# Start-up of the first projection: splitting the activations into high and low parts across ScalarE and VectorE

A Trainium2 kernel in raw Bass, reviewed for correctness before it was run.

## The reference

~~~python
import jax, jax.numpy as jnp
from jax import lax
import numpy as np
D_MODEL = 2048
BATCH = 1
SEQ = 256
DEPTH = 1
D_MIX = D_MODEL
D_CONV = D_MIX // 2
CONV_HEADS = 16
D_POOL = D_MIX - D_CONV
POOL_WINDOWS = (2, 4, 8, 16)
N_POOL_GROUPS = len(POOL_WINDOWS)
POOL_GROUP_DIM = D_POOL // N_POOL_GROUPS
CONV_WIDTH = 3
D_IN_PROJ = 3 * D_CONV + D_POOL
D_FF = 4 * D_MODEL
EPS = 1e-6
kernel_name = "hybrid_shortconv_pool_sqrelu_trunk"
def _rmsnorm(x, g):
    xf = x.astype(jnp.float32)
    r = lax.rsqrt(jnp.mean(xf * xf, axis=-1, keepdims=True) + EPS)
    return (xf * r).astype(x.dtype) * g
def _short_conv_mixer(b, c, xt, conv_w):
    u = c * xt
    s = u.shape[1]
    u_pad = jnp.pad(u, ((0, 0), (CONV_WIDTH - 1, 0), (0, 0)))
    conv = conv_w[0] * u_pad[:, 0:s] + conv_w[1] * u_pad[:, 1:s + 1] + conv_w[2] * u_pad[:, 2:s + 2]
    return b * conv
def _pool_mixer(v, pool_w, pool_scale):
    bsz, s, _ = v.shape
    vg = v.reshape(bsz, s, N_POOL_GROUPS, POOL_GROUP_DIM)
    csum = jnp.cumsum(vg.astype(jnp.float32), axis=1)
    pos = jnp.arange(s, dtype=jnp.float32)
    outs = []
    for g, w in enumerate(POOL_WINDOWS):
        cs = csum[:, :, g]
        lagged = jnp.pad(cs[:, :s - w], ((0, 0), (w, 0), (0, 0)))
        count = jnp.minimum(pos + 1.0, float(w))[None, :, None]
        mean = (cs - lagged) / count
        outs.append(mean.astype(v.dtype) - vg[:, :, g])
    d = jnp.stack(outs, axis=2)
    y = jnp.einsum('bsgc,gcd->bsgd', d, pool_w).reshape(bsz, s, D_POOL)
    return y * pool_scale
def setup_inputs(seed: int = 0) -> dict:
    key = jax.random.key(seed)
    ks = jax.random.split(key, 12)
    f32 = jnp.float32
    x = jax.random.normal(ks[0], (BATCH, SEQ, D_MODEL), f32)
    w_in = jax.random.normal(ks[1], (DEPTH, D_MODEL, D_IN_PROJ), f32) * D_MODEL ** -0.5
    conv_w = jax.random.normal(ks[2], (DEPTH, CONV_WIDTH, D_CONV), f32) * CONV_WIDTH ** -0.5
    pool_w = jax.random.normal(ks[3], (DEPTH, N_POOL_GROUPS, POOL_GROUP_DIM, POOL_GROUP_DIM), f32) * POOL_GROUP_DIM ** -0.5
    pool_scale = 1.0 + 0.1 * jax.random.normal(ks[4], (DEPTH, D_POOL), f32)
    w_out = jax.random.normal(ks[5], (DEPTH, D_MIX, D_MODEL), f32) * D_MIX ** -0.5
    norm_mix = 1.0 + 0.05 * jax.random.normal(ks[6], (DEPTH, D_MODEL), f32)
    norm_mlp = 1.0 + 0.05 * jax.random.normal(ks[7], (DEPTH, D_MODEL), f32)
    w_up = jax.random.normal(ks[8], (DEPTH, D_MODEL, D_FF), f32) * D_MODEL ** -0.5
    w_down = jax.random.normal(ks[9], (DEPTH, D_FF, D_MODEL), f32) * D_FF ** -0.5
    norm_final = 1.0 + 0.05 * jax.random.normal(ks[10], (D_MODEL,), f32)
    return {"x": x, "w_in": w_in, "conv_w": conv_w, "pool_w": pool_w, "pool_scale": pool_scale,
            "w_out": w_out, "norm_mix": norm_mix, "norm_mlp": norm_mlp, "w_up": w_up,
            "w_down": w_down, "norm_final": norm_final}
def reference(x, w_in, conv_w, pool_w, pool_scale, w_out, norm_mix, norm_mlp, w_up, w_down, norm_final):
    for l in range(DEPTH):
        h = _rmsnorm(x, norm_mix[l])
        proj = jnp.einsum('bsd,de->bse', h, w_in[l])
        b = proj[..., 0:D_CONV]
        c = proj[..., D_CONV:2 * D_CONV]
        xt = proj[..., 2 * D_CONV:3 * D_CONV]
        v = proj[..., 3 * D_CONV:]
        y_conv = _short_conv_mixer(b, c, xt, conv_w[l])
        y_pool = _pool_mixer(v, pool_w[l], pool_scale[l])
        y = jnp.concatenate([y_conv, y_pool], axis=-1)
        x = x + jnp.einsum('bse,ed->bsd', y, w_out[l])
        h = _rmsnorm(x, norm_mlp[l])
        u = jax.nn.relu(jnp.einsum('bsd,df->bsf', h, w_up[l]))
        x = x + jnp.einsum('bsf,fd->bsd', u * u, w_down[l])
    return _rmsnorm(x, norm_final)
_drawn_inputs = setup_inputs
def setup_inputs(seed=0):
    import zlib
    import numpy as np
    out = dict(_drawn_inputs(seed))
    spreads = {}
    factors = {}
    for name, (base, spread) in spreads.items():
        noise = np.random.default_rng([zlib.crc32(name.encode()), seed]).standard_normal(out[name].shape)
        drawn = base * np.exp(spread * noise) if base else spread * noise
        out[name] = __import__('jax').numpy.asarray(drawn.astype(out[name].dtype))
    for name, factor in factors.items():
        out[name] = (out[name] * factor).astype(out[name].dtype)
    return out
~~~

## The kernel before

This version passed the check below.

Parts that the change does not touch are left out, as marked.

~~~python
import concourse.bass as bass
from concourse import mybir
from contextlib import ExitStack
import numpy as np
D = 2048
S = 256
P = 128
D_CONV = D_POOL = D // 2
WINDOWS = (2, 4, 8, 16)
GROUP = D_POOL // len(WINDOWS)
D_FF = 4 * D
EPS = 1e-6
KT = D // P
NT = 4
BLOCK_COLS = NT * P
CHUNKS = 4
CK = KT // CHUNKS
CHUNK_W = CK * BLOCK_COLS
IN_BLOCKS = (3 * D_CONV + D_POOL) // BLOCK_COLS
OUT_BLOCKS = D // BLOCK_COLS
FIRST_OUT = IN_BLOCKS
W_UP = FIRST_OUT + OUT_BLOCKS
UPS = D_FF // BLOCK_COLS
LEAD = 2
SEVENS = UPS - 1
SLICES = UPS // 2
OUT_UNITS = 2
OUT_ITEMS = 22
FIRST_UP = FIRST_OUT + 6
SKIPPED = CHUNKS * FIRST_UP - CHUNKS * FIRST_OUT - OUT_ITEMS
FIRST_ITEM = CHUNKS * FIRST_UP
PLAINS = 4
PLAIN_OF = ((0, 0), (1, 0), (0, 1), (1, 1))
PLAIN_RAW = (0, 1, 0, 0)
PLAIN_BANK = (0, 2)
# ... lines 36 to 49 left out
ITEM = {name: FIRST_ITEM + i for i, name in enumerate(item_order())}
# ... lines 51 to 54 left out
OUT = {name: CHUNKS * FIRST_OUT + i for i, name in enumerate(out_order())}
S7, A11, N6, S5, A12, N3, A22, A21 = range(8)
QUADS = 7
POOL_JOBS = 2
HALVES = S // P
IN_CROSSES = IN_BLOCKS + POOL_JOBS
POOL_AFTER = 6
PAD = max(WINDOWS) // 2
EDGE = max(WINDOWS)
G_MIX, G_MLP = 0, KT
GAINS = 2 * KT
CONV_W = 2 * KT
POOL_SCALE = CONV_W + 3 * (KT // 2)
EDGE_INV = POOL_SCALE + KT // 2
IDENT = EDGE_INV + len(WINDOWS) * EDGE
PARAMS = IDENT + P
X_GROUPS = ((1, 2), (2, 4), (4, 8), (8, 12), (12, KT))
WARM_UP = 10
def turn(n):
    return n if isinstance(n, int) and n < POOL_AFTER else n + POOL_JOBS
def build(nc, x_t, x_rows, w_stream, w_quads, pool_w, params, g_final, out):
    F32, F32R = mybir.dt.float32, mybir.dt.float32r
    ALU, ACT = mybir.AluOpType, mybir.ActivationFunctionType
    ctx = ExitStack()
    with ctx:
        def sb(name, shape, dt=F32):
            return ctx.enter_context(nc.sbuf_tensor(name, shape, dt))
        def sem(name):
            return ctx.enter_context(nc.semaphore(name))
# ... lines 84 to 86 left out
        x = sb("x", [P, HALVES, D])
        act_a = sb("act_a", [P, KT, 2 * S], F32R)
        act_b = sb("act_b", [P, KT, 2 * S], F32R)
        mix_mem = sb("mix_mem", [P, (KT // 2) * (PAD + S) + (KT // 2) * (2 + S)])
# ... lines 91 to 99 left out
        ps = ctx.enter_context(nc.psum_tensor("ps", [P, 2 * NT, 2 * S], F32))
# ... lines 101 to 122 left out
        pool_lo = act_b[:, 12:16, :]
        params_loaded = sem("params_loaded")
        consts_loaded = sem("consts_loaded")
        pool_w_loaded = sem("pool_w_loaded")
# ... lines 127 to 135 left out
        summed = sem("summed")
        x_hi_ready = sem("x_hi_ready")
        x_lo_ready = sem("x_lo_ready")
        act_hi_ready = sem("act_hi_ready")
# ... lines 140 to 242 left out
        def lo(a, k0, k1):
            return a[:, k0:k1, S:2 * S]
        def col(c):
            return prm[:, c:c + 1]
        def x_tile(k):
            return x_feat[:, k, :] if k else first[:, 0:S]
        def x_group(k):
# ... lines 250 to 410 left out
        def _(pe):
# ... lines 412 to 428 left out
            def pair(bank, weights_hi, weights_lo, act, first, last):
# ... lines 430 to 434 left out
                return mm
            def gemm_block(n, src, half, acts_before=None, norm=None, norm_after=0,
                           before_pool=False, turn_after=None):
                if not (isinstance(n, int) and n < 2):
                    pe.wait_ge(summed, n - 1 if before_pool else turn(n) - 1)
                for c in range(CHUNKS):
                    if acts_before is not None:
                        pe.wait_ge(act_ready, acts_before + (c + 1))
                    pe.wait_ge(hi_ready, 4 * n + (c + 1))
                    hi_of_chunk(src, c, half)
                    if norm is not None and c == norm_after // CK:
                        pe.wait_ge(summed, turn(n))
                        spread_norm(norm)
                    pe.wait_ge(lo_ready, 4 * n + (c + 1))
                    lo_of_chunk(src, c, half).then_inc(chunk_used, 1)
                    if turn_after is not None and c == 0:
                        turn_x(turn_after)
            def spread_norm(r):
# ... lines 453 to 483 left out
            for k in range(KT):
# ... lines 485 to 490 left out
                for nt in range(NT):
                    at = BLOCK_COLS * (k % CK) + P * nt
                    by_hi(nt, w_hi[:, c, at:at + P], act_a[:, k, :], k == 0)
                if is_last(k):
                    pe.wait_ge(lo_ready, c + 1)
                else:
                    pe.wait_ge(piece_lo, k - c + 1)
                for nt in range(NT):
                    at = BLOCK_COLS * (k % CK) + P * nt
                    mm = by_lo(nt, w_lo[:, c, at:at + P], act_a[:, k, :], k == KT - 1)
                if is_last(k):
                    mm.then_inc(chunk_used, 1)
            pe.wait_ge(consts_set, 2)
            gemm_block(1, act_a, 1, norm=0, norm_after=11)
            pe.wait_ge(inv_rms_ready, 1)
            with pe.Fori(1, POOL_AFTER // 2) as i:
                gemm_block(2 * i, act_a, 0, before_pool=True)
                gemm_block(2 * i + 1, act_a, 1, before_pool=True)
            pe.wait_ge(pool_w_ready, 1)
            for j in range(POOL_JOBS):
                pool_job(j)
            gemm_block(6, act_a, 0)
            gemm_block(7, act_a, 1)
            def weights_of(of, g, k):
                return of[:, g % 4, BLOCK_COLS * k:BLOCK_COLS * (k + 1)]
# ... lines 516 to 539 left out
            def out_plain(which, o):
# ... lines 541 to 546 left out
                for k in range(CK):
                    for at in (0, S):
                        for t in range(HALVES):
                            pe.matmul(ps[:, bank + t, :], act_a[:, tile + k, at + P * t:at + P * (t + 1)],
                                      weights_of(w_hi, g, k), start=not second and k == 0 and at == 0,
                                      stop=False)
                pe.wait_ge(lo_ready, g + 1)
                for k in range(CK):
                    for t in range(HALVES):
                        mm = pe.matmul(ps[:, bank + t, :], act_a[:, tile + k, P * t:P * (t + 1)],
                                       weights_of(w_lo, g, k), start=False,
                                       stop=second and k == CK - 1)
# ... lines 559 to 590 left out
            def lead_block(t):
                for c in range(CHUNKS):
# ... lines 593 to 595 left out
                    pe.wait_ge(hi_ready, g + 1)
                    hi_of_chunk(act_a, c, t)
                    if t == 1 and c == 1:
                        pe.wait_ge(summed, turn(W_UP) + 1)
                        spread_norm(1)
                    pe.wait_ge(lo_ready, g + 1)
                    lo_of_chunk(act_a, c, t).then_inc(chunk_used, 1)
                    if t == 0 and c < 2:
                        turn_x(2 + c)
# ... lines 605 to 608 left out
            def up_chunk(t, c):
# ... lines 610 to 613 left out
                for k in range(CK):
                    for nt in range(NT):
                        at = BLOCK_COLS * k + P * nt
                        by_hi(nt, w_hi[:, g % 4, at:at + P], act_a[:, CK * c + k, :],
                              c == 0 and k == 0)
                pe.wait_ge(lo_ready, g + 1)
                for k in range(CK):
                    for nt in range(NT):
                        at = BLOCK_COLS * k + P * nt
                        mm = by_lo(nt, w_lo[:, g % 4, at:at + P], act_a[:, CK * c + k, :],
                                   c == CHUNKS - 1 and k == CK - 1)
                mm.then_inc(chunk_used, 1)
# ... lines 626 to 667 left out
                pe.wait_ge(hi_ready, g + 1)
                for k in range(CK):
                    for at in (0, P):
                        for t in halves:
                            pe.matmul(ps[:, bank + t, :], quads[:, of_half[t], k, at:at + P],
                                      weights_of(w_hi, g, k), start=k2 == 0 and k == 0 and at == 0,
                                      stop=False)
                pe.wait_ge(lo_ready, g + 1)
                for k in range(CK):
                    for t in halves:
                        mm = pe.matmul(ps[:, bank + t, :], quads[:, of_half[t], k, 0:P],
                                       weights_of(w_lo, g, k), start=False,
                                       stop=k2 == 1 and k == CK - 1)
                if done:
                    mm.then_inc(chunk_used, 1)
                return mm
            d, last_slice = SEVENS - 1, SLICES - 1
            pe.wait_ge(quad_ready, quad_count(last_slice, A21))
            pe.wait_ge(summed, turn(W_UP) + UPS)
            plain(0, range(HALVES), True)
            pe.wait_ge(folded, fold_count(d - 1, "n3_b22"))
            term("a11_b11", d, A11, NT, True)
            pe.wait_ge(quad_ready, quad_count(last_slice, A22))
            plain(1, range(HALVES), True)
            pe.wait_ge(folded, fold_count(d, "a11_b11"))
            term("n6_t2", d, N6, NT, False)
            plain(2, range(HALVES), True)
            pe.wait_ge(folded, fold_count(d, "n6_t2"))
            term("s5_t1", d, S5, NT, False)
            term("a12_b21", d, A12, NT + 3, True)
            pe.wait_ge(folded, fold_count(d, "s5_t1"))
            term("n3_b22", d, N3, NT, False)
            plain(3, (0,), True)
            term("a22_t4", d, A22, bank_b(d), False)
            plain(3, (1,), False).then_inc(half_done, 1)
        @block.scalar
        def _(act):
            act.dma_start(first[:, 0:S + GAINS], params[:, 0:S + GAINS]).then_inc(params_loaded, 16)
            def split(n, c):
                act.wait_ge(raw_loaded[c], 16 * n + 16)
                if not (isinstance(n, int) and n == 0):
                    act.wait_ge(chunk_used, 4 * n + (c - 3))
                act.activation(w_hi[:, c, :], w_raw[:, c, :], ACT.Copy).then_inc(hi_ready, 1)
            def take_cross(t, parity):
                if not (isinstance(t, int) and t == 0):
                    act.wait_ge(summed, t)
                act.activation(cross[:, :, :], bank_halves(parity, 1), ACT.Copy).then_inc(cross_ready, 1)
            def take_block(n, parity):
                act.wait_ge(chunk_used, 4 * n + 4)
                take_cross(turn(n), parity)
            def section(n, parity):
                for c in range(CHUNKS - 1):
                    split(n, c)
                take_block(n - 1, parity)
                split(n, CHUNKS - 1)
            def square_half(t, j, count):
                act.wait_ge(ssq_ready, count - HALVES)
                act.activation(junk(count % 2), x[:, t, BLOCK_COLS * j:BLOCK_COLS * (j + 1)],
                               ACT.Square, accum_out=ssq[:, t, j:j + 1]).then_inc(ssq_ready, 1)
            def square_rows(j, before):
                for t in range(HALVES):
                    square_half(t, j, before + t + 1)
            def root(r, t0, t1):
                act.wait_ge(mean_ready, r + 1)
                act.activation(tok_root[:, t0:t1], tok_mean[:, t0:t1], ACT.Sqrt)\
                   .then_inc(root_ready, 1)
            def take_spread(r):
                act.wait_ge(spread, r + 1)
                act.activation(inv_rms[:, :], ps[:, 0, 0:S], ACT.Copy).then_inc(inv_rms_ready, 1)
            act.wait_ge(consts_set, 1)
            act.activation(tok_root[:, 0:1], ones[:, 0:1], ACT.Sqrt)
            act.wait_ge(params_loaded, 16)
            for k in range(KT):
                for i in x_group(k):
                    act.wait_ge(x_loaded[i], 16)
                act.activation(act_a[:, k, 0:S], x_tile(k), ACT.Copy, scale=col(G_MIX + k))\
                   .then_inc(x_hi_ready, 1)
                act.wait_ge(raw_loaded[k // CK] if is_last(k) else piece_loaded[k], 16)
                act.activation(w_hi[:, k // CK, piece(k)], w_raw[:, k // CK, piece(k)], ACT.Copy)\
                   .then_inc(hi_ready if is_last(k) else piece_hi, 1)
            act.wait_ge(x_lo_ready, KT)
            act.dma_start(pool_raw, pool_w[:, :]).then_inc(pool_w_loaded, 16)
            split(1, 0)
            split(1, 1)
            take_block(0, 0)
            for t in range(HALVES):
                act.wait_ge(x_rows_loaded[t], 16)
                act.activation(junk_wide(t), x[:, t, :], ACT.Square, accum_out=ssq[:, t, 0:1])\
                   .then_inc(ssq_ready, 1)
            root(0, 0, HALVES)
            split(1, 2)
            split(1, 3)
            def diff(g):
                act.wait_ge(diff_ready, g + 1)
                act.activation(hi(act_b, 2 * g, 2 * g + 2), win[:, g % 2, :, PAD:PAD + S], ACT.Copy)\
                   .then_inc(diff_hi, 1)
            split(2, 0)
            take_spread(0)
            act.wait_ge(pool_w_loaded, 16)
            act.activation(pool_hi, pool_raw.rearrange("p (g w) -> p g w", g=4), ACT.Copy)\
               .then_inc(pool_hi_ready, 1)
            split(2, 1)
            split(2, 2)
            diff(0)
            take_block(1, 1)
            split(2, 3)
            diff(1)
            split(3, 0)
            split(3, 1)
            diff(2)
            split(3, 2)
            take_block(2, 0)
            split(3, 3)
            section(4, 1)
            diff(3)
            section(5, 0)
            for c in range(CHUNKS - 1):
                split(6, c)
            take_block(5, 1)
            act.wait_ge(consts_loaded, 16)
            for j in range(POOL_JOBS):
                act.wait_ge(pool_done, j + 1)
                take_cross(POOL_AFTER + j, j)
                act.wait_ge(summed, POOL_AFTER + j + 1)
                for i in range(NT):
                    mm = act.activation(act_b[:, NT * j + i, 0:S], val[:, i, :], ACT.Copy,
                                        scale=col(POOL_SCALE + NT * j + i))
                mm.then_inc(act_hi_ready, 1)
                for i in range(NT):
                    mm = act.activation((held, cross)[j][:, i, :], val[:, i, :], ACT.Copy,
                                        scale=col(POOL_SCALE + NT * j + i))
                mm.then_inc(pool_scaled, 1)
                if j == 0:
                    split(6, CHUNKS - 1)
            def hi_of(g, raw, inc=1):
                act.wait_ge(chunk_used, g - 3)
                act.activation(w_hi[:, g % 4, :], raw, ACT.Copy).then_inc(hi_ready, inc)
            def combo_split(nth, src):
                act.wait_ge(combo_ready, nth + 1)
                act.activation(quad_hi_of(combos[nth]), src, ACT.Copy).then_inc(combo_hi, 1)
            def conv_hi(j):
                act.wait_ge(value_ready, j + 1)
                act.wait_ge(chunk_used, CHUNKS * (FIRST_OUT - 1) + 3 + j)
                act.activation(hi(act_a, 2 * CK + CK * j, 3 * CK + CK * j), val[:, :, :], ACT.Copy)\
                   .then_inc(act_hi_ready, 1)
            def out_hi(which, o):
                g = OUT[which, o]
                slot, nth = {"a_n0": (0, 0), "b_n0": (0, 1), "a_n1": (1, 0), "b_n1": (1, 1),
                             "a11_b11": (2, 0), "a12_b21": (3, 0), "n3_b22": (3, 1)}[which]
                act.wait_ge(raw_loaded[slot], 16 * out_raws(slot, o, nth))
                last = which == "b_n1" and o == OUT_UNITS - 1
                hi_of(g, w_raw[:, slot, :], 1 + (SKIPPED if last else 0))
# ... lines 820 to 823 left out
            def turned_hi(j):
                act.wait_ge(turned, j + 1)
                for i in range(NT):
                    a = act.activation(act_a[:, NT * j + i, 0:S], turned_tile(j, i), ACT.Copy,
                                       scale=col(G_MLP + NT * j + i))
                a.then_inc(act_hi_ready, 1)
            def lead_hi(t, c):
# ... lines 831 to 891 left out
            def take_up(t):
# ... lines 893 to 896 left out
                banks = bank_halves(1 if t == 1 else 0, 1)
                act.activation(cross[:, :, :], banks, ACT.Copy).then_inc(cross_ready, 1)
            def square_up(t):
                act.wait_ge(value_ready, 2 + t + 1)
                to = up_values(t)
                act.activation(to[:, :, :], to[:, :, :], ACT.Square).then_inc(squared, 1)
            def quad_hi(s, g, src, used_by=None):
                if s and used_by:
                    act.wait_ge(chunk_used, ITEM[used_by, 2 * s - 1] + 1)
                act.activation(quad_hi_of(g), src, ACT.Copy).then_inc(quad_hi_ready, 1)
            for c in range(CHUNKS):
                lead_hi(1, c)
# ... lines 909 to 1006 left out
            def scale_rows(t):
                act.wait_ge(r_ready, 2 + t + 1)
                act.wait_ge(x_times_g, 2 + t)
                for j in (2, 0):
                    xj = x[:, t, BLOCK_COLS * j:BLOCK_COLS * (j + 1)]
                    act.activation(xj, xj, ACT.Copy, scale=r_tok[:, t:t + 1]).then_inc(out_by_act, 1)
            act.wait_ge(folded, fold_count(d, "a22_t4"))
            square_half(1, 0, before + 7)
            scale_rows(0)
            act.wait_ge(half_updated, 2)
            square_half(1, 3, before + 8)
            root(3, 1, 2)
            scale_rows(1)
            act.wait_ge(out_by_act, 4)
            act.dma_start(out[:, 1, 0:BLOCK_COLS], x[:, 1, 0:BLOCK_COLS])\
               .then_inc(out_stored, 16)
        @block.vector
        def _(dve):
            def split(n, c):
                dve.wait_ge(hi_ready, 4 * n + (c + 1))
                dve.tensor_tensor(out=w_lo[:, c, :], in0=w_raw[:, c, :],
                                  in1=w_hi[:, c, :].bitcast(F32), op=ALU.subtract)\
                   .then_inc(lo_ready, 1)
            def add_halves(t, parity, crosses):
                dve.wait_ge(cross_ready, crosses)
                dve.tensor_tensor(out=val[:, :, :], in0=bank_halves(parity, 0),
                                  in1=cross[:, :, :], op=ALU.add).then_inc(summed, 1)
                dve.wait_ge(summed, t + 1)
            def section(n, before_last, parity, crosses):
                for c in range(CHUNKS - 1):
                    split(n, c)
                add_halves(turn(n - 1), parity, crosses)
                before_last()
                split(n, CHUNKS - 1)
            def by_token():
                return inv_rms[:, None, :].to_broadcast([P, NT, S])
            def times_inv_rms(count, to):
                dve.tensor_tensor(out=to, in0=val[:, :, :], in1=by_token(), op=ALU.mult)\
                   .then_inc(normed, 1)
                dve.wait_ge(normed, count)
            def conv_lo(j):
                k0 = 2 * CK + CK * j
                dve.wait_ge(value_ready, j + 1)
                dve.wait_ge(act_hi_ready, 3 + j)
                dve.tensor_tensor(out=lo(act_a, k0, k0 + NT), in0=val[:, :, :],
                                  in1=hi(act_a, k0, k0 + NT).bitcast(F32), op=ALU.subtract)\
                   .then_inc(act_ready, 1)
                dve.wait_ge(act_ready, 3 + j)
            def lo_of_scaled(to, src, c):
                return dve.scalar_tensor_tensor(out=to[:, S:2 * S], in0=src, scalar=col(c),
                                                in1=to[:, 0:S].bitcast(F32),
                                                op0=ALU.mult, op1=ALU.subtract)
            def sum_squares(r, t0, t1, first, count):
                dve.wait_ge(ssq_ready, count)
                dve.tensor_reduce(out=tok_sum[:, t0:t1], in_=ssq[:, t0:t1, 0:OUT_BLOCKS],
                                  axis=mybir.AxisListType.X, op=ALU.add).then_inc(ssq_summed, 1)
                dve.wait_ge(ssq_summed, first)
            def token_mean(t0, t1, sums):
                dve.tensor_scalar(tok_mean[:, t0:t1], sums, 1.0 / D, EPS, op0=ALU.mult, op1=ALU.add)\
                   .then_inc(mean_ready, 1)
            def token_rms(r, t0, t1):
                mean, inv, tmp = tok_mean[:, t0:t1], tok_inv[:, t0:t1], tok_tmp[:, t0:t1]
                def step(i, op):
                    op.then_inc(newton, 1)
                    dve.wait_ge(newton, 4 * r + i + 1)
                dve.wait_ge(root_ready, r + 1)
                step(0, dve.reciprocal(inv, tok_root[:, t0:t1]))
                step(1, dve.tensor_tensor(out=tmp, in0=mean, in1=inv, op=ALU.mult))
                step(2, dve.tensor_tensor(out=tmp, in0=tmp, in1=inv, op=ALU.mult))
                step(3, dve.tensor_scalar(tmp, tmp, -0.5, 1.5, op0=ALU.mult, op1=ALU.add))
                dve.tensor_tensor(out=r_tok[:, t0:t1], in0=inv, in1=tmp, op=ALU.mult)\
                   .then_inc(r_ready, 1)
                dve.wait_ge(r_ready, r + 1)
            def spread_rms(r):
                token_mean(0, HALVES, ssq[:, :, 0] if r == 0 else tok_sum)
                token_rms(r, 0, HALVES)
                for t in range(HALVES):
                    dve.tensor_scalar(diag[:, t, :], prm[:, IDENT:IDENT + P], r_tok[:, t:t + 1], None,
                                      op0=ALU.mult).then_inc(diag_ready, 1)
            for k in range(KT):
                dve.wait_ge(x_hi_ready, k + 1)
                lo_of_scaled(act_a[:, k, :], x_tile(k), G_MIX + k).then_inc(x_lo_ready, 1)
                if is_last(k):
                    dve.wait_ge(hi_ready, k // CK + 1)
                else:
                    dve.wait_ge(piece_hi, k - k // CK + 1)
                dve.tensor_tensor(out=w_lo[:, k // CK, piece(k)], in0=w_raw[:, k // CK, piece(k)],
                                  in1=w_hi[:, k // CK, piece(k)].bitcast(F32), op=ALU.subtract)\
                   .then_inc(lo_ready if is_last(k) else piece_lo, 1)
            split(1, 0)
            split(1, 1)
            add_halves(0, 0, 1)
            dve.wait_ge(ssq_ready, HALVES)
            dve.wait_ge(consts_loaded, 16)
            spread_rms(0)
            split(1, 2)
            split(1, 3)
            steps = [0]
            def window(op):
                op.then_inc(window_step, 1)
                steps[0] += 1
                dve.wait_ge(window_step, steps[0])
            def diff(g):
                vg = v[:, 2 * g:2 * g + 2, :]
                src, to = vg, 0
                n_steps = g + 1
                to = (g + 1 + n_steps - 1) % 2
                for i in range(n_steps):
                    shift = 1 << i
                    dst = win[:, to, :, :]
                    window(dve.tensor_tensor(out=dst[:, :, PAD:PAD + S], in0=src[:, :, PAD:PAD + S],
                                             in1=src[:, :, PAD - shift:PAD + S - shift], op=ALU.add))
                    src, to = dst, 1 - to
                d = win[:, g % 2, :, :]
                edge_inv = prm[:, EDGE_INV + EDGE * g:EDGE_INV + EDGE * (g + 1)]
                edge_inv = edge_inv[:, None, :].to_broadcast([P, 2, EDGE])
                window(dve.tensor_tensor(out=d[:, :, PAD:PAD + EDGE], in0=src[:, :, PAD:PAD + EDGE],
                                         in1=edge_inv, op=ALU.mult))
                window(dve.tensor_tensor(out=d[:, :, PAD:PAD + EDGE], in0=d[:, :, PAD:PAD + EDGE],
                                         in1=vg[:, :, PAD:PAD + EDGE], op=ALU.subtract))
                dve.scalar_tensor_tensor(out=d[:, :, PAD + EDGE:PAD + S],
                                         in0=src[:, :, PAD + EDGE:PAD + S],
                                         scalar=1.0 / WINDOWS[g], in1=vg[:, :, PAD + EDGE:PAD + S],
                                         op0=ALU.mult, op1=ALU.subtract).then_inc(diff_ready, 1)
            def diff_lo(g):
                d = win[:, g % 2, :, :]
                dve.wait_ge(diff_hi, g + 1)
                dve.tensor_tensor(out=lo(act_b, 2 * g, 2 * g + 2), in0=d[:, :, PAD:PAD + S],
                                  in1=hi(act_b, 2 * g, 2 * g + 2).bitcast(F32), op=ALU.subtract)\
                   .then_inc(diff_act, 1)
                dve.wait_ge(diff_act, g + 1)
            def take_v(j):
                times_inv_rms(j + 1, v[:, NT * j:NT * j + NT, PAD:PAD + S])
            split(2, 0)
            dve.wait_ge(consts_set, 2)
            dve.wait_ge(inv_rms_ready, 1)
            dve.wait_ge(pool_hi_ready, 1)
            dve.tensor_tensor(out=pool_lo, in0=pool_raw.rearrange("p (g w) -> p g w", g=4),
                              in1=pool_hi.bitcast(F32), op=ALU.subtract).then_inc(pool_w_ready, 1)
            split(2, 1)
            dve.wait_ge(v_pads_zero, 1)
            take_v(0)
            diff(0)
            split(2, 2)
            diff_lo(0)
            add_halves(turn(1), 1, 2)
            take_v(1)
            diff(1)
            split(2, 3)
            diff_lo(1)
            split(3, 0)
            diff(2)
            split(3, 1)
            diff_lo(2)
            split(3, 2)
            def c_block(j):
                def go():
# ... lines 1164 to 1166 left out
                    times_inv_rms(3 + 2 * j, uj)
                    dve.tensor_tensor(out=uj, in0=uj, in1=by_token(), op=ALU.mult)\
                       .then_inc(normed, 1)
                return go
            def take_xt(j):
                uj = u[:, NT * j:NT * j + NT, 2:2 + S]
                dve.tensor_tensor(out=uj, in0=uj, in1=val[:, :, :], op=ALU.mult).then_inc(gated, 1)
                dve.wait_ge(gated, j + 1)
            def convolve(j):
                for tap in range(3):
                    for i in range(NT * j, NT * j + NT):
                        w = col(CONV_W + (KT // 2) * tap + i)
                        to = conv[:, i, PAD:PAD + S]
                        if tap == 0:
                            op = dve.tensor_scalar(to, u[:, i, 0:S], w, None, op0=ALU.mult)
                        else:
                            op = dve.scalar_tensor_tensor(out=to, in0=u[:, i, tap:tap + S],
                                                          scalar=w, in1=to,
                                                          op0=ALU.mult, op1=ALU.add)
                    op.then_inc(taps, 1)
                    dve.wait_ge(taps, 3 * j + tap + 1)
# ... lines 1188 to 1192 left out
            def b_block(j):
                def go():
                    times_inv_rms(7 + j, val[:, :, :])
                    dve.tensor_tensor(out=val[:, :, :], in0=val[:, :, :],
                                      in1=conv[:, NT * j:NT * j + NT, PAD:PAD + S], op=ALU.mult)\
                       .then_inc(value_ready, 1)
                return go
# ... lines 1200 to 1241 left out
            combo(2, dve.scalar_tensor_tensor(out=combo_a, in0=held[:, :, 0:P], scalar=-1.0,
                                              in1=combo_b, op0=ALU.mult, op1=ALU.subtract))
            combo_low(1, combo_b)
            combo_low(2, combo_a)
            combo(3, dve.scalar_tensor_tensor(out=combo_b, in0=combo_a, scalar=-1.0,
                                              in1=cross[:, :, 0:P], op0=ALU.mult, op1=ALU.subtract))
            split(7, 1)
            combo_low(3, combo_b)
# ... lines 1250 to 1277 left out
            def turned_lo(j):
                dve.wait_ge(act_hi_ready, 4 + j + 1)
                for i in range(NT):
                    op = lo_of_scaled(act_a[:, NT * j + i, :], turned_tile(j, i), G_MLP + NT * j + i)
                op.then_inc(act_ready, 1)
            def lead_lo(t, c):
# ... lines 1284 to 1342 left out
            def add_up(t):
# ... lines 1344 to 1349 left out
                dve.scalar_tensor_tensor(out=to[:, :, :], in0=to[:, :, :], scalar=0.0, in1=by_token(),
                                         op0=ALU.max, op1=ALU.mult).then_inc(value_ready, 1)
            def quad_lo(s, g, src):
                dve.wait_ge(quad_hi_ready, quad_count(s, g))
# ... lines 1354 to 1378 left out
            for t in range(LEAD, UPS):
# ... lines 1380 to 1389 left out
                if folding:
                    made(dve.tensor_tensor(out=part_0, in0=val[:, :, P:S], in1=held[:, :, P:S],
                                           op=ALU.subtract))
                    made(dve.scalar_tensor_tensor(out=part_1, in0=held[:, :, 0:P], scalar=-1.0,
                                                  in1=part_0, op0=ALU.mult, op1=ALU.subtract))
                else:
                    make_s7()
# ... lines 1397 to 1403 left out
                if folding:
                    quad_lo(s, N6, part_1)
                    quad_lo(s, S5, part_0)
                    made(dve.scalar_tensor_tensor(out=part_1, in0=part_1, scalar=-1.0,
                                                  in1=val[:, :, 0:P], op0=ALU.mult, op1=ALU.subtract))
                else:
                    quad_lo(s + 1, S7, part_2)
# ... lines 1411 to 1434 left out
            def times_g(j, t0, t1, squares):
                dve.wait_ge(ssq_ready, before + squares)
                xj = x[:, t0:t1, BLOCK_COLS * j:BLOCK_COLS * (j + 1)]
                gj = g_row[:, None, BLOCK_COLS * j:BLOCK_COLS * (j + 1)]\
                    .to_broadcast([P, t1 - t0, BLOCK_COLS])
                dve.tensor_tensor(out=xj, in0=xj, in1=gj, op=ALU.mult).then_inc(x_times_g, 1)
            def add_rows_of(j, f, bank):
                dve.wait_ge(chunk_used, ITEM["plain", f] + 1)
# ... lines 1443 to 1457 left out
            made(dve.scalar_tensor_tensor(out=part_1, in0=held[:, :, 0:P], scalar=-1.0,
                                          in1=part_0, op0=ALU.mult, op1=ALU.subtract))
            fold("a22_t4", d - 1, bank_b(d - 1), 1, 0, ALU.add)
            quad_lo(last_slice, N6, part_1)
# ... lines 1462 to 1465 left out
            made(dve.scalar_tensor_tensor(out=part_1, in0=part_1, scalar=-1.0,
                                          in1=val[:, :, 0:P], op0=ALU.mult, op1=ALU.subtract))
            quad_lo(last_slice, N3, part_1)
            fold("n6_t2", d, NT, 1, 0, ALU.add)
# ... lines 1470 to 1489 left out
            def sum_most(t, squares):
# ... lines 1491 to 1493 left out
                tail_step(dve.tensor_scalar(tok_sum[:, t:t + 1], tok_sum[:, t:t + 1], 1.0 / D, EPS,
                                            op0=ALU.mult, op1=ALU.add))
            def half_mean(t, squares):
                dve.wait_ge(ssq_ready, before + squares)
                dve.scalar_tensor_tensor(out=tok_mean[:, t:t + 1], in0=ssq[:, t, 3:4], scalar=1.0 / D,
                                         in1=tok_sum[:, t:t + 1], op0=ALU.mult, op1=ALU.add)\
                   .then_inc(mean_ready, 1)
                dve.wait_ge(mean_ready, 2 + t + 1)
            def half_rms(t):
                mean, inv, tmp = tok_mean[:, t:t + 1], tok_inv[:, t:t + 1], tok_tmp[:, t:t + 1]
                half = tok_sum[:, t:t + 1]
                tail_step(dve.tensor_scalar(half, mean, -0.5, None, op0=ALU.mult))
                dve.wait_ge(root_ready, 2 + t + 1)
                tail_step(dve.reciprocal(inv, tok_root[:, t:t + 1]))
                tail_step(dve.scalar_tensor_tensor(out=tmp, in0=inv, scalar=half, in1=inv,
                                                   op0=ALU.mult, op1=ALU.mult))
                dve.scalar_tensor_tensor(out=r_tok[:, t:t + 1], in0=tmp, scalar=1.5, in1=inv,
                                         op0=ALU.add, op1=ALU.mult).then_inc(r_ready, 1)
                dve.wait_ge(r_ready, 2 + t + 1)
            def scale(t, j):
                cols = slice(BLOCK_COLS * j, BLOCK_COLS * (j + 1))
                dve.scalar_tensor_tensor(out=x[:, t, cols], in0=x[:, t, cols],
                                         scalar=r_tok[:, t:t + 1], in1=g_row[:, cols],
                                         op0=ALU.mult, op1=ALU.mult).then_inc(out_by_dve, 1)
            dve.wait_ge(chunk_used, ITEM["plain", 3] + 1)
            update(0)
# ... lines 1520 to 1523 left out
            half_rms(0)
            scale(0, 3)
            sum_most(1, 7)
            scale(0, 1)
            dve.wait_ge(half_done, 1)
            update(1)
            times_g(0, 1, HALVES, 7)
            half_mean(1, 8)
            half_rms(1)
            scale(1, 3)
            scale(1, 1)
def blocks_of(w, order):
    w = w.reshape(CHUNKS, CK, P, -1, BLOCK_COLS)[:, :, :, order]
    return w.transpose(3, 0, 2, 1, 4).reshape(len(order) * CHUNKS, P, CHUNK_W)
def kernel(x, w_in, conv_w, pool_w, pool_scale, w_out, norm_mix, norm_mlp, w_up, w_down, norm_final):
# ... lines 1539 to 1566 left out
    ins = [nc.dram_tensor(name, a.shape, F32, kind="ExternalInput").ap() for name, a in arrays.items()]
    out = nc.dram_tensor("out", (P, HALVES, D), F32, kind="ExternalOutput").ap()
# ... lines 1569 to 1573 left out
~~~

## The change

The start of the kernel scales each tile of x by its gain, rounds it to F32R for the high half, and lets VectorE form the low half from the remainder. This version moves the high half of tile 0 from ScalarE to VectorE, which is idle until then and needs only the `first` transfer. ScalarE can then go straight to rounding the first weight piece, so the first matmul can begin earlier. Tiles 1 to 15 keep their old path, and all sixteen high halves still count on `x_hi_ready`.

~~~diff
--- before.py
+++ after.py
@@ -739,10 +739,11 @@
             act.wait_ge(params_loaded, 16)
             for k in range(KT):
                 for i in x_group(k):
                     act.wait_ge(x_loaded[i], 16)
-                act.activation(act_a[:, k, 0:S], x_tile(k), ACT.Copy, scale=col(G_MIX + k))\
-                   .then_inc(x_hi_ready, 1)
+                if k:
+                    act.activation(act_a[:, k, 0:S], x_tile(k), ACT.Copy, scale=col(G_MIX + k))\
+                       .then_inc(x_hi_ready, 1)
                 act.wait_ge(raw_loaded[k // CK] if is_last(k) else piece_loaded[k], 16)
                 act.activation(w_hi[:, k // CK, piece(k)], w_raw[:, k // CK, piece(k)], ACT.Copy)\
                    .then_inc(hi_ready if is_last(k) else piece_hi, 1)
             act.wait_ge(x_lo_ready, KT)
@@ -1082,8 +1083,11 @@
                 token_rms(r, 0, HALVES)
                 for t in range(HALVES):
                     dve.tensor_scalar(diag[:, t, :], prm[:, IDENT:IDENT + P], r_tok[:, t:t + 1], None,
                                       op0=ALU.mult).then_inc(diag_ready, 1)
+            dve.wait_ge(params_loaded, 16)
+            dve.tensor_scalar(act_a[:, 0, 0:S], x_tile(0), col(G_MIX), None, op0=ALU.mult)\
+               .then_inc(x_hi_ready, 1)
             for k in range(KT):
                 dve.wait_ge(x_hi_ready, k + 1)
                 lo_of_scaled(act_a[:, k, :], x_tile(k), G_MIX + k).then_inc(x_lo_ready, 1)
                 if is_last(k):
~~~

## The check

The check is the build for the chip, then a run in the instruction-level simulator with its race detector on. The run must end, and the outputs must be finite and agree with the reference within bounds. The ways it can end:

A. it passes
B. a data race: two accesses to the same memory (SBUF, PSUM or DRAM) that nothing orders, a PSUM bank conflict among them
C. a semaphore race: a wait that different increments can meet, or an increment or clear that is not ordered with a wait and can change what the wait sees
D. deadlock or hang: instructions wait on each other for ever, whether the build finds the cycle, the simulator stops, or the run times out
E. NaN or inf turns up in an output or on the way
F. wrong values: finite, but they differ from the reference by more than the check allows
G. a read of memory that was never written or still holds another tile's data, or an access out of bounds
H. the build refuses the kernel: no space, an operand or instruction that the hardware rules do not allow, or a check of the builder such as low-precision accumulation
I. the chip stops the program with an error

## The review, before the run

**The new instruction and its inputs.** `dve.tensor_scalar(act_a[:, 0, 0:S], x_tile(0), col(G_MIX), None, op0=ALU.mult)` reads `first[:, 0:S]` and one gain column. Both should arrive with the `first[:, 0:S + GAINS]` load, provided `prm` aliases the tail of `first`. VectorE now waits for that load itself with `dve.wait_ge(params_loaded, 16)`. The `X_GROUPS` start at tile 1, so tile 0 needs no `x_loaded`. This is safe.

**Shapes, dtype, numerics.** The output is [P, 256] F32R from fp32 with a [P, 1] scalar. The same `tensor_scalar` form with `None` is used in `spread_rms` and `convolve`. VectorE already writes F32R in `lo_of_scaled` and in the `w_lo` splits. The low half is computed from the stored high half, so a small difference in rounding is compensated. No width or bank rule is touched, and PSUM is not involved.

**Totals.** `x_hi_ready` gets 1 increment from VectorE and 15 from ScalarE, 16 = KT in all. The largest visible wait is `k + 1 = 16`. VectorE issues its own increment before its first wait, and ScalarE's loop waits on nothing from VectorE. No deadlock follows.

**Which increment meets which wait.** Before the change, ScalarE made all increments in tile order, so value k + 1 meant tiles 0 to k were done. Now two engines count on one semaphore.

ScalarE at k = 0 skips the activation, waits for `piece_loaded[0]`, rounds a weight piece, then at k = 1 waits for `x_loaded` and increments `x_hi_ready`. Nothing on that path waits for VectorE's `tensor_scalar`.

- For k ≥ 1, value k + 1 comes either from VectorE plus ScalarE tiles 1..k, or, for k up to 14, from ScalarE tiles 1..k+1. Tile k is finished in both cases, so its data are safe.
- For k = 0, `dve.wait_ge(x_hi_ready, k + 1)` asks for 1. VectorE's increment for tile 0 can meet it, and so can ScalarE's increment for tile 1. The second says nothing about `act_a[:, 0, 0:S]`.

**What hangs on that wait.** The next instruction is `lo_of_scaled(act_a[:, 0, :], ...)`, with `in1=to[:, 0:S].bitcast(F32)`: it reads the 256 columns VectorE has just written. Being on one engine does not close this. The Trainium skill's VectorE page says a same-engine read after write can be stale without a semaphore. This kernel follows that rule elsewhere, as in `step`, `window` and `add_halves`, each of which waits on its own increment.

**Likely timing.** VectorE needs one 256-column multiply after the parameter load. ScalarE needs a weight piece, a 512-column copy and another activation before its first increment. The simulated order will very likely be VectorE first, and the numbers would then be right. That order comes from durations only, and the race detector looks for ordering. A count of 1 reachable by unordered increments of two engines is ambiguous whatever the run shows.

**Downstream.** PE code for the k loop is partly not shown. It multiplies `act_a[:, k, :]`, both halves, so it should depend on `x_lo_ready`, which VectorE alone increments visibly. `act.wait_ge(x_lo_ready, KT)` still counts 16. The piece and chunk semaphores (`piece_hi`, `hi_ready`, `piece_lo`, `lo_ready`) keep their counts. ScalarE no longer writes tile 0 here, so the two engines do not write the same bytes.

**Least trusted place.** The first `x_hi_ready` wait in VectorE's loop deserves the least trust. A separate semaphore for VectorE's tile 0 would close it. A report could instead name the unordered write and read of `act_a[:, 0, 0:S]`, but the ambiguous wait comes first.

Chances: A 12%, B 10%, C 73%, D 1%, E 0.5%, F 1%, G 1%, H 1%, I 0.5%.

Forecast: C

## The result

The version failed with a semaphore race.

~~~text
SemaphoreRace: DVE (I-7094) waits for semaphore $135 x_hi_ready >= 1, which can be met by DVE (I-7092) (incremented it to 1) and also by Activation (I-5965) (incremented it to 2): on hardware the wait may pass after either.
~~~

## The repair

A later version passed the same check. Against the failing version:

~~~diff
--- before.py
+++ after.py
@@ -129,18 +129,19 @@
         raw_loaded = [sem(f"raw_loaded{c}") for c in range(CHUNKS)]
         piece_hi = sem("piece_hi")
         piece_lo = sem("piece_lo")
         hi_ready = sem("hi_ready")
         lo_ready = sem("lo_ready")
         chunk_used = sem("chunk_used")
         cross_ready = sem("cross_ready")
         summed = sem("summed")
         x_hi_ready = sem("x_hi_ready")
+        first_hi_ready = sem("first_hi_ready")
         x_lo_ready = sem("x_lo_ready")
         act_hi_ready = sem("act_hi_ready")
         act_ready = sem("act_ready")
         value_ready = sem("value_ready")
         x_rows_loaded = [sem(f"x_rows_loaded{t}") for t in range(HALVES)]
         ssq_ready = sem("ssq_ready")
         ssq_summed = sem("ssq_summed")
         mean_ready = sem("mean_ready")
         root_ready = sem("root_ready")
@@ -1080,21 +1081,24 @@
                 dve.wait_ge(r_ready, r + 1)
             def spread_rms(r):
                 token_mean(0, HALVES, ssq[:, :, 0] if r == 0 else tok_sum)
                 token_rms(r, 0, HALVES)
                 for t in range(HALVES):
                     dve.tensor_scalar(diag[:, t, :], prm[:, IDENT:IDENT + P], r_tok[:, t:t + 1], None,
                                       op0=ALU.mult).then_inc(diag_ready, 1)
             dve.wait_ge(params_loaded, 16)
             dve.tensor_scalar(act_a[:, 0, 0:S], x_tile(0), col(G_MIX), None, op0=ALU.mult)\
-               .then_inc(x_hi_ready, 1)
+               .then_inc(first_hi_ready, 1)
             for k in range(KT):
-                dve.wait_ge(x_hi_ready, k + 1)
+                if k:
+                    dve.wait_ge(x_hi_ready, k)
+                else:
+                    dve.wait_ge(first_hi_ready, 1)
                 lo_of_scaled(act_a[:, k, :], x_tile(k), G_MIX + k).then_inc(x_lo_ready, 1)
                 if is_last(k):
                     dve.wait_ge(hi_ready, k // CK + 1)
                 else:
                     dve.wait_ge(piece_hi, k - k // CK + 1)
                 dve.tensor_tensor(out=w_lo[:, k // CK, piece(k)], in0=w_raw[:, k // CK, piece(k)],
                                   in1=w_hi[:, k // CK, piece(k)].bitcast(F32), op=ALU.subtract)\
                    .then_inc(lo_ready if is_last(k) else piece_lo, 1)
             split(1, 0)
~~~

## Which parts matter

Each of these was run through the same check:

- only the part of the repair at lines 138 to 138 (from `x_lo_ready = sem("x_lo_ready")`) of the failing version: failed with a semaphore race, as before

## Why

The change makes two engines count on one semaphore with nothing ordering their increments. VectorE now runs `dve.tensor_scalar(act_a[:, 0, 0:S], x_tile(0), col(G_MIX), None, op0=ALU.mult)` with `.then_inc(x_hi_ready, 1)`. ScalarE keeps its increment on the same semaphore, but under `if k:`, so its first one comes at k = 1.

VectorE's loop still asks `dve.wait_ge(x_hi_ready, k + 1)`. Only trip k = 0 asks for 1. It is meant to prove that tile 0's high half is written, because `lo_of_scaled` then reads it through `in1=to[:, 0:S].bitcast(F32)`.

A count of 1 does not say which engine made it. ScalarE at k = 0 waits for a weight piece and rounds it. At k = 1 it waits for `x_loaded` and scales tile 1. Nothing on that path waits for VectorE.

- If VectorE finishes first, its tile 0 makes the count 1.
- If ScalarE finishes tile 1 first, that makes the count 1 and the wait passes with no word about tile 0.

The message matches this. I-7092 on DVE raised the count to 1, I-5965 on Activation raised it to 2, and the wait of I-7094 for `>= 1` accepts either. The simulated run took the intended order, and the tool objected because nothing enforces it. In the version before, ScalarE made all sixteen increments in tile order, so the same wait had one meaning.

The repair gives VectorE's write its own semaphore. `tensor_scalar` increments `first_hi_ready`, and trip k = 0 waits `dve.wait_ge(first_hi_ready, 1)`, which only that increment can meet.

`x_hi_ready` then has a single visible producer, ScalarE, with 15 increments for tiles 1 to 15. Tile k brings it to k, so `dve.wait_ge(x_hi_ready, k)` is the right threshold for k ≥ 1. This is a cure: every wait again means that the tile about to be read is finished, and the write of tile 0 is ordered before its read.

The declaration `first_hi_ready = sem("first_hi_ready")` is needed for a name to count on, but it removes nothing by itself. The run with that part alone failed with the semaphore race as before. The edits in VectorE's code therefore carry the repair.

They were not run apart from each other. By count, moving only the increment would leave trip k = 15 waiting for 16 when 15 are made, which is a hang (not run). The lowered threshold thus belongs to the repair as much as the new semaphore does.

The evidence does not settle whether the waits at k ≥ 1 of the failing version would also have been reported, since the message names only the first one. It also does not show whether the move to VectorE saves time.

## On a chip

Harm is possible but needs unlikely timing: if ScalarE's tile 1 increment arrived before VectorE's `tensor_scalar` had landed, `lo_of_scaled` could subtract stale columns of `act_a[:, 0, 0:S]` and give a wrong low half for tile 0. This rests on the code and on the Trainium skill's VectorE page, which reports stale same-engine reads after a write when no semaphore stands between them. No run on a chip is shown, and by durations VectorE would very likely finish first.

## The review in hindsight

The forecast was right, and the deciding step was listing who can bring `x_hi_ready` to 1: "VectorE's increment for tile 0 can meet it, and so can ScalarE's increment for tile 1." The review also expected VectorE to come first in the simulated order, and the tool's counts of 1 and then 2 show that. It rightly refused to take that order as proof.

The proposed cure is right but incomplete. "A separate semaphore for VectorE's tile 0 would close it" omits that `x_hi_ready` would then reach only 15, while the loop's last trip waits for `k + 1 = 16`. The review had counted "1 increment from VectorE and 15 from ScalarE" itself, so the need to lower the threshold to k could be read from its own totals.

## What to carry to other kernels

When one step of a counted sequence moves to another engine, its increment should not stay on the old semaphore unless waits order it among the others or every wait asks for the total: a threshold proves a particular step only if every set of increments that can reach it contains that step. For each wait, list every set of increments that can reach the value; a total that adds up does not make the wait unambiguous. When the moved step gets its own semaphore, recount the thresholds left on the old one. Issue order on VectorE does not replace a wait on its own write.
